# A change to a kernel

A Trainium2 kernel in Tile. Each change is traced through the code before it is run; then its result is given, and at the end why.

## The inputs

From the reference program:

~~~python
D_MODEL = 1024
BATCH = 1
SEQ = 256
DEPTH = 1
GRID_W = 64
CTX_LEN = 256
HEAD_DIM = 64
N_Q_HEADS = 8
N_KV_HEADS = 2
Q_PER_KV = N_Q_HEADS // N_KV_HEADS
ATTN_WIDTH = N_Q_HEADS * HEAD_DIM
KV_WIDTH = N_KV_HEADS * HEAD_DIM
WINDOW = 128
BLOCK = 128
ROPE_BASE = 10000.0
ROPE_PAIRS = HEAD_DIM // 4
CONV_WIDTH = D_MODEL // 2
CONV_K = 3
PEER_HEADS = 8
PEER_KEY_DIM = 256
PEER_N_KEYS = 128
PEER_N_EXPERTS = PEER_N_KEYS * PEER_N_KEYS
PEER_TOPK = 16
PEER_CHUNK = 128
N_MOD = 6
EPS = 1e-6
NEG_INF = -1e30
PROJ_SIZES = (ATTN_WIDTH, KV_WIDTH, KV_WIDTH, CONV_WIDTH, CONV_WIDTH, CONV_WIDTH, D_MODEL, D_MODEL)
PROJ_WIDTH = sum(PROJ_SIZES)
PROJ_SPLITS = tuple(int(s) for s in np.cumsum(PROJ_SIZES)[:-1])
KV_START = ATTN_WIDTH
KV_END = ATTN_WIDTH + 2 * KV_WIDTH
CHUNK = 64
N_META = 16
Q_BLOCK = 128
MLA_HEADS = 8
MLA_Q_RANK = 384
MLA_KV_RANK = 256
MLA_NOPE = 128
MLA_ROPE = 64
MLA_V = 128
ROPE_HALF = MLA_ROPE // 2
ROPE_THETA = 10000.0
GLA_HEADS = 4
GLA_DV = D_MODEL
def setup_inputs(seed=0):
    out = dict(first_inputs(seed))
    for name, value in second_inputs(seed + 1).items():
        if name != "x":
            out[name + "_2"] = value
    return out
def setup_inputs(seed=0):
    import zlib
    import numpy as np
    out = dict(_drawn_inputs(seed))
    spreads = {}
    factors = {'attn_sink': 5.771,
     'mla_q_norm_2': 8.0,
     'mla_kv_norm_2': 7.13,
     'qn_nope_2': 8.0,
     'qn_pe_2': 8.0,
     'kn_nope_2': 8.0,
     'kn_pe_2': 8.0,
     'gla_norm_2': 30.064,
     'gla_b_a_2': 3.889,
     'norm_ffn_2': 8.0}
    for name, (base, spread) in spreads.items():
        noise = np.random.default_rng([zlib.crc32(name.encode()), seed]).standard_normal(out[name].shape)
        drawn = base * np.exp(spread * noise) if base else spread * noise
        out[name] = jnp.asarray(drawn.astype(out[name].dtype))
    for name, factor in factors.items():
        out[name] = (out[name] * factor).astype(out[name].dtype)
    return out
~~~

## The kernel

This version passes the check below. Parts that the changes do not touch are left out, as marked.

~~~python
from contextlib import ExitStack
import numpy as np
import concourse.bass as bass
import concourse.tile as tile
from concourse import mybir
F32 = mybir.dt.float32
F32R = mybir.dt.float32r
F16 = mybir.dt.float16
U32 = mybir.dt.uint32
AF = mybir.ActivationFunctionType
ALU = mybir.AluOpType
AX = mybir.AxisListType
# ... lines 13 to 15 left out
D = 1024
KC = 8
T = 256
META = 16
# ... lines 20 to 22 left out
class Stream:
    def __init__(self, nc, pool, order, raw_bufs=4, part_bufs=3):
        self.nc, self.pool, self.order = nc, pool, order
        self.raw_bufs, self.part_bufs = raw_bufs, part_bufs
        self.loaded, self.ready, self.pos = [], [], 0
        self.extra, self.turn = None, 0
        self.lag, self.rest = False, None
        self.guests, self.lent, self.home = [], 0, 0
    def load_to(self, n):
        while len(self.loaded) < min(n, len(self.order)):
            _, _, src, raw_only = self.order[len(self.loaded)]
            f = src.shape[1]
            if self.guests:
                t = self.guests.pop(0)()
            else:
                t = self.pool.tile([128, 1024], F32, name="raw", tag="raw", bufs=self.raw_bufs)
            self.nc.sync.dma_start(t[:, :f], src)
            self.loaded.append((t, f))
    def split_to(self, n):
        nc = self.nc
        while len(self.ready) < min(n, len(self.order)):
            k = len(self.ready)
            self.load_to(k + 1)
            t, f = self.loaded[k]
            self.loaded[k] = None
            kind, use, _, raw_only = self.order[k]
            if raw_only:
# ... lines 50 to 59 stand in the diff
                    nc.vector.tensor_sub(lo[:, :f], t[:, :f], hi[:, :f].bitcast(F32)), self.load_to(k + self.ahead()))
                self.ready.append((hi, lo))
                if self.lag:
# ... lines 63 to 68 stand in the diff
        if self.rest is not None:
            rest, self.rest = self.rest, None
            rest()
    def get(self, kind):
        while self.order[self.pos][3]:
            self.split_to(self.pos + 1)
            self.pos += 1
        assert self.order[self.pos][0] == kind, (self.order[self.pos][0], kind)
        self.split_to(self.pos + 1)
        if self.pos == len(self.ready) - 1:
            self.late()
        hi, lo = self.ready[self.pos]
        self.ready[self.pos] = None
        self.pos += 1
        return hi, lo
    def slots(self):
        return self.part_bufs + (self.extra is not None)
    def advance(self, limit=9):
        ahead, n = 0, self.pos
        while ahead < min(self.slots(), limit) and n < len(self.order):
            if not self.order[n][3]:
                ahead += 1
            n += 1
        self.split_to(n)
def program(tc, A, upto=99):
    nc = tc.nc
    ctx = ExitStack()
    with ctx:
        ctx.enter_context(tc.manual_schedule())
        const = ctx.enter_context(tc.tile_pool(name="const", bufs=1))
        wpool = ctx.enter_context(tc.tile_pool(name="wpool", bufs=1))
        Build(tc, nc, A, const, wpool).run(upto)
class Build:
    def __init__(self, tc, nc, A, const, wpool):
        self.tc, self.nc, self.A, self.const = tc, nc, A, const
        self.order, self.tasks, self.since, self.short = [], [[], []], 0, 4
        self.stream = Stream(nc, wpool, self.order)
        self.plan()
        self.cc = self.load("cc")
# ... lines 108 to 116 left out
        self.hh = const.tile([128, KC, T], F32R, name="hh")
        self.hl = const.tile([128, KC, T], F32R, name="hl")
# ... lines 119 to 126 left out
    def want(self, kind, name, n=None, use=None):
        ap = self.A[name]
        for i in range(ap.shape[0]) if n is None else n:
            self.order.append((kind, use, ap[i], use is not None))
    def spawn(self, g, late=0):
        if next(g, self) is not self:
            self.tasks[late].append(g)
    def step(self):
        for late in range(2):
            now, self.tasks[late] = self.tasks[late], []
            now = [g for g in now if next(g, self) is not self]
            self.tasks[late] = now + self.tasks[late]
    def flush(self):
        while self.tasks[0] or self.tasks[1]:
            self.step()
    def mm3(self, out, parts, first=True, last=True):
        n = len(parts)
        for i, ((sh, sl), (mh, ml)) in enumerate(parts):
# ... lines 145 to 147 left out
    def mm(self, ps, kind, i, xh, xl, width=T, nk=KC, per=1, cache={}):
        if i % per == 0:
            self.stream.advance()
            cache[kind] = tuple(w[:, :per * nk * 128].rearrange("p (a k n) -> p a k n", a=per, k=nk)
                                for w in self.stream.get(kind))
        wh, wl = cache[kind]
        p = ps.tile([128, width], F32, name="pz", tag="mm", bufs=3)
        self.mm3(p[:, :width], [((wh[:, i % per, k, :], wl[:, i % per, k, :]), (xh[:, k, :width], xl[:, k, :width]))
                                for k in range(nk)])
        self.since += nk
        if self.since >= self.short:
            self.since = 0
            self.step()
        return p[:, :width]
    def split(self, hi, lo, src, copy=None):
        (copy or self.nc.scalar.copy)(hi, src)
        self.nc.vector.tensor_sub(lo, src, hi.bitcast(F32))
    def sums(self, out, sq, first, last, weight=None):
        w = (self.one if weight is None else weight).to_broadcast([128, 128])
        self.nc.tensor.matmul(out, w, sq, start=first, stop=last)
    def use_exp(self):
        self.nc.scalar.preload_act_table_set("natural_log_exp_and_others")
    def inv_root(self, out, sums, scale, eps=None):
        eps = self.eps if eps is None else eps
        self.nc.scalar.activation(out, sums, AF.Ln, bias=eps[:out.shape[0]], scale=scale)
        self.nc.scalar.activation(out, out, AF.Exp, scale=-0.5)
    def front(self, kind, p, xh, xl, width=T):
        n = len(p)
        w = [[t.rearrange("p (k n) -> p k n", k=KC) for t in self.stream.get(kind)] for _ in range(n)]
        for k in range(KC):
            for j in range(n):
                for i in range(2):
                    self.nc.tensor.matmul(p[j], w[j][i][:, k, :], xh[:, k, :width], start=k == i == 0, stop=False,
                                          skip_group_check=True)
        for j in range(n):
            for k in range(KC):
                self.nc.tensor.matmul(p[j], w[j][0][:, k, :], xl[:, k, :width], start=False, stop=k == KC - 1,
                                      skip_group_check=True)
            self.step()
            yield p[j]
            self.stream.advance(self.stream.slots() - n + 1 + j)
    def spread(self, ps, cols, w, tag):
        p = ps.tile([128, 512], F32, name="pb", tag=tag)
        for tt in range((w + 127) // 128):
            m = min(128, w - tt * 128)
            c = cols(tt, m)
            n = 128 // len(c)
            for a, one in enumerate(c):
                self.nc.tensor.matmul(p[a * n:a * n + n, tt * 128:tt * 128 + m], one.to_broadcast([m, n]),
                                      self.ident[:m, :m], start=True, stop=True)
        return p[:, :w]
    def run(self, upto):
        self.block1_pre()
        if upto <= 1:
            return
        with self.tc.tile_pool(name="ps", bufs=1, space=PSUM) as self.ps:
            self.rest_of_it(upto)
    def rest_of_it(self, upto):
        self.peer("1")
        if upto <= 2:
            return
        self.block2_pre()
        if upto <= 3:
# ... lines 211 to 218 stand in the diff
            self.want("mod", "w_mod_b", [i for _, i in zip(range(n), mod)], self.mod_b)
        for i in range(28):
            if i == 3:
                self.want("kv", "w_in_kv")
            self.want("z", "w_in_z", [i])
            beside(i >= 13 or i == 8)
        for kind, name in (("co", "w_conv_out"), ("ao", "w_attn_out")):
            for i in range(4):
                self.want(kind, name, [i])
                beside(kind == "co")
        for i in range(8):
            self.want("mix", "w_mix_out", [i])
            beside(2 <= i < 6)
        self.want("pq1", "pw_q1")
        self.want("u1", "u1")
        for i in range(128):
            self.want("v1", "v1", [i])
            beside(i >= 70 and i % 6 == 0)
        assert next(mod, None) is None
        self.want("gq", "w2_gq", (0, 1))
        for kind in ("cq", "ckv", "kpe"):
            self.want(kind, "w2_" + kind)
        self.mixed = []
        light = [("uq", i) for i in range(6)] + [("ukv", i) for i in range(4)]
        for kind, i in [("gk", i) for i in range(4)] + [("gq", 2), ("gq", 3)] + [(k, i) for k in ("gv", "gg") for i in range(8)]:
            self.mixed += [(kind, i)] + light[:1]
            light = light[1:]
        for kind, i in self.mixed:
            self.want(kind, "w2_" + kind, [i])
        for kind in ("ga", "om", "gb", "og", "ow"):
            self.want(kind, "w2_" + kind)
        self.want("pq2", "pw_q2")
        self.want("u2", "u2")
        self.want("v2", "v2")
    def mod_b(self, t):
# ... lines 254 to 256 left out
        c = self.cc[:, k, 0:1]
# ... lines 258 to 260 left out
        else:
            self.nc.vector.scalar_tensor_tensor(self.macc, t, c, self.macc, op0=ALU.mult, op1=ALU.add)
        if k == KC - 1:
            self.spawn(self.mod_cols(n, self.macc))
    def mod_cols(self, n, acc):
        nc = self.nc
        yield
        yield
        p = self.mod_tile(1)
        for j in range(8):
            nc.tensor.matmul(p[:, j:j + 1], acc[:, j * 128:j * 128 + 128], self.one, start=True, stop=True)
        yield
        m = self.mod2[:, n * 8:n * 8 + 8]
        nc.vector.tensor_add(m, p, m)
        if n == 2:
            nc.vector.scalar_tensor_tensor(self.a2, m, 1.0, self.n12[:, 1, :], op0=ALU.add, op1=ALU.mult)
        if n == 3:
            nc.vector.tensor_scalar(m, m, 1.0 / SCALE, None, op0=ALU.mult)
    def block1_pre(self):
        tc, nc, A, const, spawn = self.tc, self.nc, self.A, self.const, self.spawn
        with ExitStack() as es:
            pool = self.pool1 = es.enter_context(tc.tile_pool(name="pre1", bufs=1))
            ps = self.ps1 = es.enter_context(tc.tile_pool(name="ps1", bufs=1, space=PSUM))
            xT = self.res
            stream = self.stream
            own = lambda: stream.pool.tile([128, 1024], F32, name="raw", tag="raw", bufs=stream.raw_bufs)
# ... lines 287 to 296 stand in the diff
            self.ident = self.load("ident")
            self.mod2 = const.tile([128, 32], F32, name="mod2")
            self.a2 = const.tile([128, KC], F32, name="a2")
            self.g2 = self.mod2[:, 24:32]
            self.mod_bn = 0
            self.mod_tile = lambda i: (
                pool.tile([128, 1024], F32, name="macc", bufs=2) if i == 0 else
                ps.tile([128, 8], F32, name="pmc", tag="mm", bufs=3))
            self.stream.extra = pool
            cc = self.cc
            nc.scalar.activation(cc, cc, AF.Silu)
            self.use_exp()
            c4 = pool.tile([128, KC, 4], F32R, name="c4")
            self.split(c4[:, :, 0:2], c4[:, :, 2:4], cc, nc.vector.tensor_copy)
            pr = [ps.tile([128, 2, 512], F32, name="pm0", tag="S", bufs=1)]
            pr = [pr[0][:4, j, :] for j in range(2)] + [ps.tile([128, 512], F32, name="pm%d" % j, tag="pt", bufs=2)[:4]
# ... lines 313 to 331 stand in the diff
            def norm(half, src, n):
                sq = pool.tile([128, KC, T], F32, name="sq")
                p = None
                for k in range(0, KC + n, n):
                    if k < KC:
                        nc.scalar.activation(sq[:, k:k + n, :], src[:, k:k + n, :], AF.Square)
                    if k:
                        p = p or ps.tile([128, T], F32, name="pst", tag="mm", bufs=3)
                        for j in range(k - n, k):
                            self.sums(p[:, :T], sq[:, j, :], j == 0, j == KC - 1)
                    yield
                r = pool.tile([128, T], F32, name="rs")
# ... lines 344 to 373 stand in the diff
            wmask = self.load("wmask", pool)
# ... lines 375 to 390 stand in the diff
                    nc.vector.scalar_tensor_tensor(ctxT[:, k, :], ctxT[:, k, :], a1[:, k, 1:2], self.rc, op0=ALU.mult,
                                                   op1=ALU.mult)
                    nc.scalar.activation(hh[:, k, T:], ctxT[:, k, :], AF.Identity, bias=mod[:, k, 1:2])
                    if k % 4 == 3:
                        yield
                for k in range(KC):
                    nc.vector.scalar_tensor_tensor(hl[:, k, T:], ctxT[:, k, :], mod[:, k, 1:2],
                                                   hh[:, k, T:].bitcast(F32), op0=ALU.add, op1=ALU.subtract)
            spawn(context())
            kh = pool.tile([128, 2, 2 * T], F32R, name="kh")
            kl = pool.tile([128, 2, 2 * T], F32R, name="kl")
            for g in range(2):
                nc.gpsimd.memset(kl[64 - 64 * g:128 - 64 * g, g, :].bitcast(F32), 0.0)
            both = ((0, slice(0, 64), slice(64, 128)), (1, slice(64, 128), slice(0, 64)))
            kT = pool.tile([128, T], F32, name="kT")
            vT = pool.tile([128, 2 * T], F32, name="vT", tag="PT", bufs=2)
            v = pool.tile([128, 4, 128], F32, name="v")
            qT = pool.tile([128, 4, T], F32, name="qT")
            def rotate(w, src):
                nc.scalar.copy(w, src)
                yield
                p = ps.tile([128, T], F32, name="prot", tag="pt", bufs=2)
                nc.tensor.matmul(p, rot, w, start=True, stop=True)
                yield
                t = pool.tile([128, T], F32, name="rtmp", tag="nt", bufs=3)
# ... lines 416 to 418 left out
            def values(half, src):
                t = vT[:, half * T:half * T + T]
                nc.scalar.copy(t, src)
                yield
                p = ps.tile([128, 2, 128], F32, name="pvt", tag="mm", bufs=3)
                for j in range(2):
                    nc.tensor.transpose(p[:, j, :], t[:, j * 128:(j + 1) * 128], self.ident)
                yield
                nc.scalar.copy(v[:, 2 * half:2 * half + 2, :], p)
            def queries():
                for b in range(4):
                    for g, own, other in both:
                        nc.scalar.copy(qs[own, b, g, :], qT[own, b, :])
# ... lines 432 to 434 left out
            def key(half, k):
                ks = slice(half * T, half * T + T)
                if not half:
# ... lines 438 to 440 left out
                for g, own, other in both:
                    nc.scalar.copy(kh[own, g, ks], k[own])
                    nc.scalar.copy(kh[other, g, ks], k[own])
# ... lines 444 to 447 left out
            for b, p in enumerate(self.front("q", [p2[:, 0, :T], p2[:, 1, :T]], hh, hl)):
                spawn(rotate(qT[:, b, :], p))
            for b in (2, 3):
                spawn(rotate(qT[:, b, :], self.mm(ps, "q", b, hh, hl)))
            def keys_values():
                for i in range(2):
                    self.stream.advance()
                    w = [t.rearrange("p (k n) -> p k n", k=KC) for t in self.stream.get("kv")]
                    for half in range(2):
                        s = slice(half * T, half * T + T)
                        p = ps.tile([128, T], F32, name="pkv", tag="mm", bufs=3)
                        self.mm3(p, [((w[0][:, k, :], w[1][:, k, :]), (hh[:, k, s], hl[:, k, s])) for k in range(KC)])
                        self.step()
                        spawn(values(half, p) if i else key(half, p))
            ah = pool.tile([128, 4, T], F32R, name="ah", tag="ah")
            al = pool.tile([128, 4, T], F32R, name="al", tag="al")
            def attend(b, qt):
                ts = slice(qt * 128, qt * 128 + 128)
                S = ps.tile([128, 2, 512], F32, name="S", tag="S", bufs=1)
# ... lines 467 to 471 left out
                nc.vector.tensor_tensor(S[:, :, far], S[:, :, far],
                                        wmask[:, qt, None, :].to_broadcast([128, 2, 128]), op=ALU.add)
# ... lines 474 to 480 left out
                P = pool.tile([128, 2, 512], F32, name="P", tag="P", bufs=2)
                for g in range(2):
                    nc.scalar.activation(P[:, g, :], S[:, g, :], AF.Exp, bias=st[:, 1, g:g + 1], scale=0.125,
# ... lines 484 to 489 left out
                for g in range(2):
                    nc.scalar.activation(P[:, g, :], P[:, g, :], AF.Copy, scale=st[:, 3, g:g + 1])
                yield
                pts = []
                for g in range(2):
                    pt = ps.tile([128, 512], F32, name="ppt", tag="pt", bufs=2)
                    for j in range(4):
                        nc.tensor.transpose(pt[:, j * 128:(j + 1) * 128], P[:, g, j * 128:(j + 1) * 128], self.ident)
# ... lines 498 to 500 left out
                for g in range(2):
                    nc.scalar.copy(PT[:, g].rearrange("p a b -> p (a b)"), pts[g])
# ... lines 503 to 514 left out
            def more():
                if at[0] in (0, 3, 6, 9, 12, 14, 17, 19):
                    spawn(attend(*units.pop(0)))
# ... lines 518 to 522 left out
            for c in range(4):
                if c == 1:
                    keys_values()
                    qs = pool.tile([128, 4, 2, T], F32R, name="qs", tag="ctxT")
                    spawn(queries())
                gc = pool.tile([128, T], F32, name="gc")
                nc.scalar.copy(gc, self.mm(ps, "z", 0, hh, hl))
                if c > 1:
                    more()
                nc.vector.tensor_mul(gcu[:, 1:T + 1], self.mm(ps, "z", 0, hh, hl), gc)
                cv = pool.tile([128, T], F32, name="cv")
                nc.scalar.activation(cv, gcu[:, 0:T], AF.Copy, scale=convw[:, c, 0:1])
                for j in (1, 2):
                    nc.vector.scalar_tensor_tensor(cv, gcu[:, j:j + T], convw[:, c, j:j + 1], cv, op0=ALU.mult,
                                                   op1=ALU.add)
                if c > 1:
                    more()
                nc.vector.tensor_mul(cv, self.mm(ps, "z", 0, hh, hl), cv)
# ... lines 541 to 543 left out
            sg = pool.tile([128, 16, T], F32, name="sg", tag="xn")
            for i in range(16):
                nc.scalar.activation(sg[:, i, :], self.mm(ps, "z", i, hh, hl), AF.Tanh, scale=0.5)
# ... lines 547 to 549 left out
            nc.vector.tensor_scalar(self.gf2, self.gf2, EPS, None, op0=ALU.add)
            mix = pool.tile([128, KC, T], F32, name="mix", tag="sq")
            mh, ml = self.hh, self.hl
            for i in range(8):
                nc.vector.scalar_tensor_tensor(mix[:, i, :], sg[:, 8 + i, :], 1.0, self.mm(ps, "co", i, ch, cl, T, 4, 2),
                                               op0=ALU.add, op1=ALU.mult)
                more()
            while left[0]:
                self.step()
# ... lines 559 to 561 left out
            nc.vector.tensor_scalar(g1, self.mod2[:, 0:8], 0.5, None, op0=ALU.mult)
            def gated(i, p):
                t = pool.tile([128, T], F32, name="mt", tag="nt", bufs=3)
                nc.vector.scalar_tensor_tensor(t, sg[:, i, :], 1.0, p, op0=ALU.add, op1=ALU.mult)
                nc.vector.tensor_add(mix[:, i, :], mix[:, i, :], t)
                yield
                nc.scalar.copy(mh[:, i, :], mix[:, i, :])
# ... lines 569 to 571 left out
            for i in range(8):
                spawn(gated(i, self.mm(ps, "ao", i, ah, al, T, 4, 2)))
            self.flush()
            self.short = 4
            self.residual(pool, ps, "mix", mh, ml, lambda i, p: nc.vector.scalar_tensor_tensor(
                xT[:, i, :], p, g1[:, i:i + 1], xT[:, i, :], op0=ALU.mult, op1=ALU.add),
                self.a2, self.mod2[:, 8:16], ("sq", "h1h"))
    def residual(self, pool, ps, kind, mh, ml, add, gain, shift, tags):
        nc = self.nc
        sq = pool.tile([128, KC, T], F32, name="sq2", tag=tags[0])
        t = pool.tile([128, KC, T], F32, name="nts", tag=tags[1])
        pss = ps.tile([128, T], F32, name="pss", tag="o", bufs=1)
        def after(i, p):
            add(i, p)
            if i < 7:
                yield
            nc.scalar.activation(sq[:, i, :], self.res[:, i, :], AF.Square)
            nc.scalar.activation(t[:, i, :], self.res[:, i, :], AF.Copy, scale=gain[:, i:i + 1])
            if i % 2 and i < 7:
                yield
                nc.vector.tensor_add(sq[:, i, :], sq[:, i, :], sq[:, i - 1, :])
            yield
            if i % 2 or i == 6:
                self.sums(pss, sq[:, i, :], i == 1, i == 7)
        self.stream.advance()
        for i, p in enumerate(self.front(kind, [ps.tile([128, T], F32, name="pz", tag="mm", bufs=3)], mh, ml)):
            self.spawn(after(i, p))
        for i in range(1, 8):
            if i == 3:
                self.stream.extra = None
            self.spawn(after(i, self.mm(ps, kind, i, mh, ml)))
        self.stream.advance(2)
        self.flush()
        r = pool.tile([128, T], F32, name="rn")
        self.inv_root(r, pss, 1.0 / D)
        for k, n in ((0, 1), (1, 1), (2, 2), (4, 2), (6, 2)):
            nc.vector.tensor_mul(t[:, k:k + n, :], t[:, k:k + n, :], r[:, None, :].to_broadcast([128, n, T]))
            if shift is None:
                nc.scalar.copy(self.hh[:, k:k + n, :], t[:, k:k + n, :])
            else:
                for j in range(k, k + n):
                    nc.scalar.activation(self.hh[:, j, :], t[:, j, :], AF.Identity, bias=shift[:, j:j + 1])
        if shift is None:
            for k in range(0, KC, 4):
                nc.vector.tensor_sub(self.hl[:, k:k + 4, :], t[:, k:k + 4, :], self.hh[:, k:k + 4, :].bitcast(F32))
        else:
            for k in range(KC):
                nc.vector.scalar_tensor_tensor(self.hl[:, k, :], t[:, k, :], shift[:, k:k + 1],
                                               self.hh[:, k, :].bitcast(F32), op0=ALU.add, op1=ALU.subtract)
        self.stream.advance()
    def peer(self, b):
        tc, nc, const = self.tc, self.nc, self.const
        with ExitStack() as es:
            cpool = es.enter_context(tc.tile_pool(name="cb" + b, bufs=1))
            ps = self.ps
            def pair(i):
# ... lines 628 to 631 left out
                nc.scalar.copy(h, c)
# ... lines 633 to 637 left out
            if 1:
                acc = [[ps.tile([128, 512], F32, name="acc%d" % (2 * tt + dh), **G[2 * tt + dh]) for dh in range(2)]
                       for tt in range(2)]
                if b == "1":
# ... lines 642 to 644 left out
                    self.spawn(self.normed_meta(ps, t[:, T:]))
# ... lines 646 to 648 left out
                def products(i, tt, v, c, halves=(0, 1)):
                    c, ts = c[i % 2], slice(tt * 128, tt * 128 + 128)
                    for n, (st, mv) in enumerate(((c[0], v[0]), (c[0], v[1]), (c[1], v[0]))):
                        for dh in halves:
                            nc.tensor.matmul(acc[tt][dh], st[:, ts], mv[:, dh * 512:dh * 512 + 512],
                                             start=i == n == 0, stop=i == 127 and n == 2, skip_group_check=True)
                if b == "2":
                    turned = cb[:, 0:8, :].rearrange("p i t -> p (i t)").rearrange("p (a d) -> p a d", a=2)
                for i in range(126):
                    v = self.stream.get("v" + b)
                    if i % 2 == 0:
                        c = nxt
                    for tt in range(2):
                        products(i, tt, v, c)
                    if i % 2 == 0:
                        nxt = pair(i + 2)
                    if b == "2" and i == 16:
                        self.spawn(self.turn(ps, turned))
                    self.step()
                    self.stream.advance(9 if i < 125 else 2)
                self.flush()
                v = [self.stream.get("v" + b) for _ in range(2)]
                self.stream.advance(1)
                end = self.leave1(cb, ps, acc) if b == "1" else self.leave2(acc, turned)
                for dh in range(2):
                    for tt in range(2):
                        for i in (126, 127):
                            products(i, tt, v[i - 126], nxt, (dh,))
                        next(end)
                for _ in range(2):
                    next(end, None)
                self.stream.advance()
# ... lines 681 to 683 left out
    def normed_meta(self, ps, t):
        nc = self.nc
        m, sq = (t[:, a * KC * META:][:, :KC * META].rearrange("p (k t) -> p k t", k=KC) for a in range(2))
# ... lines 687 to 691 left out
        nc.scalar.activation(sq, m, AF.Square)
        yield
        p = ps.tile([128, META], F32, name="pstm", tag="o")
        for k in range(KC):
            self.sums(p, sq[:, k, :], k == 0, k == 7)
        yield
        self.inv_root(rm, p, 1.0 / D)
        sh = [128, KC, META]
        nc.vector.tensor_tensor(m, m, self.gains[:, 8:16, None].to_broadcast(sh), op=ALU.mult)
        nc.vector.tensor_tensor(m, m, rm[:, None, :].to_broadcast(sh), op=ALU.mult)
    def leave1(self, cb, ps, acc):
        nc, x = self.nc, self.res
        self.use_exp()
        sq = cb[:, 16:24, :]
# ... lines 706 to 708 left out
        def copy(n):
            (nc.vector.tensor_copy, nc.scalar.copy)[n % 2](y[:, n, :], acc[n % 2][n // 2])
        def turn(n):
            for q in range(2):
                if n % 2 == 0:
                    back[n // 2 * 2 + q] = ps.tile([128, 2, T], F32, name="back", tag="mm", bufs=3)
                o = back[n // 2 * 2 + q]
                for j in range(2):
                    d = (2 * q + j) * 128
                    nc.tensor.transpose(o[:, j, n % 2 * 128:n % 2 * 128 + 128], y[:, n, d:d + 128], self.ident)
        def chunk(k):
            if k < KC:
                nc.vector.scalar_tensor_tensor(x[:, k, :], back[k // 2][:, k % 2, :], self.mod2[:, 24 + k:25 + k],
                                               x[:, k, :], op0=ALU.mult, op1=ALU.add)
                nc.scalar.activation(sq[:, k, :], x[:, k, :], AF.Square)
                nc.scalar.activation(self.hh[:, k, :], x[:, k, :], AF.Copy, scale=self.ggx[:, k:k + 1])
            if 0 < k <= KC:
                j = k - 1
                nc.vector.scalar_tensor_tensor(self.hl[:, j, :], x[:, j, :], self.ggx[:, j:j + 1],
                                               self.hh[:, j, :].bitcast(F32), op0=ALU.mult, op1=ALU.subtract)
            if k > 1:
                j = k - 2
                self.sums(p, sq[:, j, :], j == 0, j == KC - 1, self.gf2[:, j:j + 1])
            if k == KC + 1:
                self.inv_root(self.r12, p, 1.0 / D, self.eps2)
        for n in range(4):
            copy(n)
            if n:
                turn(n - 1)
# ... lines 738 to 744 left out
        turn(3)
# ... lines 746 to 750 left out
    def turn(self, ps, out):
        for tt in range(2):
            for q in range(2):
                p = ps.tile([128, 512], F32, name="pt", tag="o")
                for j in range(4):
                    self.nc.tensor.transpose(p[:, j * 128:j * 128 + 128],
                                             self.res[:, 4 * q + j, tt * 128:tt * 128 + 128], self.ident)
                yield
                self.nc.scalar.copy(out[:, tt, q * 512:q * 512 + 512], p)
                yield
    def leave2(self, acc, x):
        for n in range(4):
            tt, dh = n % 2, n // 2
            o = x[:, tt, dh * 512:dh * 512 + 512]
            self.nc.vector.scalar_tensor_tensor(o, acc[tt][dh], 1.0 / SCALE, o, op0=ALU.mult, op1=ALU.add)
            self.nc.sync.dma_start(self.A["out"][:, tt, dh * 512:dh * 512 + 512], o)
            yield
    def peer_act(self, b, cpool, ps, cb, pair):
        nc, spawn = self.nc, self.spawn
# ... lines 770 to 773 left out
        S = rows_of(96, 16).rearrange("p (a h n) -> p a h n", a=2, n=128)
# ... lines 775 to 781 left out
        nc.vector.tensor_copy(iota2, iota[:, :, None].to_broadcast([128, 128, 2]))
        seen, rows, have = [0], [0], [0]
        def choose():
            off = [0]
            def take(shape, dt=F32):
# ... lines 787 to 794 left out
                names = " ".join("abcd"[:len(shape) - 1])
# ... lines 796 to 803 left out
            for h in range(8):
# ... lines 805 to 825 left out
                for tt in range(2):
                    ts = top[tt][0]
                    V.tensor_tensor(cand[:, tt], ts[:, h, 0, :, None].to_broadcast([128, 16, 16]),
                                    ts[:, h, 1, None, :].to_broadcast([128, 16, 16]), op=ALU.add)
# ... lines 830 to 846 left out
            for tt in range(2):
# ... lines 848 to 852 left out
                nc.vector.tensor_tensor(g, bs, bs[:, :, 0:1].to_broadcast([128, 8, 16]), op=ALU.subtract)
# ... lines 854 to 865 left out
                for q in range(2):
                    for h0 in (0, 4):
                        hs = slice(h0, h0 + 4)
                        nc.vector.tensor_tensor(oh, iota2[:, None, None, 0:16, 0].to_broadcast(sh),
                                                af[:, q, hs, :, None].to_broadcast(sh), op=ALU.is_equal)
                        yield 1.1
                        nc.vector.tensor_tensor(oh, oh, tf[:, hs, q, None, :].to_broadcast(sh), op=ALU.mult)
# ... lines 873 to 877 left out
                nc.vector.tensor_tensor(g, g, sm[:, :, None].to_broadcast([128, 8, 16]), op=ALU.mult)
                yield 0.5
                p = ps.tile([128, 3, 128], F32, name="pl", tag="o")
                for q, src in enumerate((ij[:, 0], ij[:, 1], g)):
                    middle.append(lambda q=q, src=src: nc.tensor.transpose(
                        p[:, q, :], src.rearrange("p a b -> p (a b)"), self.ident))
                yield None
                ts = slice(tt * 128, tt * 128 + 128)
                nc.scalar.copy(lists[:, 0:2, ts], p[:, 0:2, :])
                nc.scalar.activation(gates[:, ts], p[:, 2, :], AF.Copy, scale=SCALE)
                hi = take([128, 64]).bitcast(F16)
                nc.scalar.activation(hi, p[:, 2, :], AF.Copy, scale=SCALE)
                nc.vector.tensor_sub(lists[:, 2, ts], gates[:, ts], hi)
                yield 0.5
        def groups():
            TG = 4
            sh = [128, TG // 2, 128, 2]
            def of(q, t0):
                l = lists[:, q, t0:t0 + TG].rearrange("p (g s) -> p g s", s=2)
                return l[:, :, None, :].to_broadcast(sh)
            def hot(t0, q):
                o = cpool.tile(sh, F16, name="o" + "ij"[q], bufs=1 + q)
                nc.vector.tensor_tensor(o, iota2[:, None].to_broadcast(sh), of(q, t0), op=ALU.is_equal)
                return o
            def weigh(t0, oi):
                w = cpool.tile([128, 2] + sh[1:], F16, name="w", bufs=2)
                for j in range(TG):
                    nc.scalar.activation(w[:, 0, j // 2, :, j % 2], oi[:, j // 2, :, j % 2], AF.Copy,
                                         scale=gates[:, t0 + j:t0 + j + 1])
                nc.vector.tensor_tensor(w[:, 1], oi, of(2, t0), op=ALU.mult)
                return hot(t0, 1), w
            def use(t0, p):
# ... lines 910 to 912 left out
                copies = [(c[:, n:, :], pk[:, n:, :])] if n < 128 else []
# ... lines 914 to 925 left out
            copies = []
            for t0 in range(0, T, TG):
# ... lines 928 to 934 left out
                copies = use(t0, p)
# ... lines 936 to 953 left out
        hh, hl = self.hh, self.hl
# ... lines 955 to 968 left out
        def tile_mm(kind):
            wh, wl = (w.rearrange("p (k n) -> p k n", k=KC) for w in self.stream.get(kind))
# ... lines 971 to 999 left out
        self.stream.lag, rest = True, None
# ... lines 1001 to 1020 left out
        self.stream.lag = False
# ... lines 1022 to 1026 left out
    def block2_pre(self):
        tc, nc, A, const, spawn = self.tc, self.nc, self.A, self.const, self.spawn
        with ExitStack() as es:
# ... lines 1030 to 1049 left out
            def mm(*a, **k):
# ... lines 1051 to 1071 left out
            def end_of_first():
                sq = pool.tile([128, KC, T], F32, name="sq", tag="at")
# ... lines 1074 to 1089 left out
            def latent(kind, nt, width, gain, raw, h, l):
                xh, xl = (self.hh, self.hl) if width == T else (nh, nl)
                rl = pool.tile([128, L2], F32, name="rsl", bufs=2)[:, :width]
                sq = pool.tile([128, 2, L2], F32, name="sql", tag="P", bufs=2)
# ... lines 1094 to 1149 left out
            turn, ready = [0], [False]
            def head(p, dst, gain, weights, count, then=None):
                n, w = dst.shape
                sq = pool.tile([128, L2], F32, name="sqh", tag="nt", bufs=3)[:n, :w]
# ... lines 1154 to 1224 left out
            scale = 192.0 ** -0.5
# ... lines 1226 to 1229 left out
            def attend(h):
                parts = (slice(288, 432), slice(0, 272))
                S = bank("S2", "S", 2)
# ... lines 1233 to 1244 left out
                P = pool.tile([128, 432], F32, name="P2", tag="P", bufs=2)
                nc.vector.memset(P[:, 272:288], 0.0)
                for q in range(2):
                    nc.scalar.activation(P[:, parts[q]], S[:, parts[q]], AF.Exp, bias=st[:, 1, q:q + 1],
                                         scale=scale, accum_out=st[:, 2, q:q + 1])
# ... lines 1250 to 1275 left out
            at = pool.tile([128, 4 * 640], F32, name="at")
# ... lines 1277 to 1345 left out
            parts = []
            def gla_head(h, o, bh):
# ... lines 1348 to 1354 left out
                sq = pool.tile([128, 2, T], F32, name="sqo", tag="P", bufs=2)
# ... lines 1356 to 1373 left out
            half = pool.tile([128, 2], F32, name="half")
# ... lines 1375 to 1465 left out
def layouts(i):
# ... lines 1467 to 1474 left out
    pos = np.arange(256)
# ... lines 1476 to 1554 left out
def kernel(**inputs):
# ... lines 1556 to 1559 left out
    A = {}
    for name, a in arrays.items():
        A[name] = nc.dram_tensor(name, a.shape, mybir.dt.from_np(a.dtype), kind="ExternalInput").ap()
    A["out"] = nc.dram_tensor("out", (128, 2, D), F32, kind="ExternalOutput").ap()
# ... lines 1564 to 1568 left out
~~~

## The check

Each version is built for the chip and then run in the instruction-level simulator with its race detector on. The run must end, and the outputs must be finite and agree with the reference within bounds. A version can fail by a data race, a semaphore race, a deadlock, NaN or inf, wrong values, a read of memory that it has not written, or a refusal by the build. The simulator fills memory that was never written with NaN and refuses most reads of bytes that still belong to an earlier tile. Tile gives a tile its slot at its first write; tiles of one tag take their slots in the order in which the code first writes them, while other ready work may be reordered; a deadlock over slots is found when the kernel is built. The race detector takes semaphore waits and drains, with what follows from them, as order. Queue order serves between TensorE's matmuls and transposes, except in the row-tile case below; on another engine it does not order a compute instruction's write after an earlier compute instruction's read, whatever the distance. It also counts as data races, when nothing orders them, two engines on one PSUM bank and 32-partition quadrant, reads included; two matmuls from different row tiles of one tiling mode into one bank and quadrant; and two Pool instructions in which different Q7 cores both read or both write the same 16 partitions, the cores being counted from each operand's start partition. A wait on an engine's compute instruction covers its earlier compute instructions. Most reads of SBUF or PSUM bytes last written under another tensor's name are refused, padding included.

## Change 1, to the kernel above

~~~diff
--- before.py
+++ after.py
@@ -50,10 +50,7 @@
                 use(t)
                 self.ready.append(None)
             else:
-                self.turn = (self.turn + 1) % self.slots()
-                pool, bufs = (self.pool, self.part_bufs) if self.turn < self.part_bufs else (self.extra, 1)
-                hi = pool.tile([128, 1024], F32R, name="whi", tag="whi", bufs=bufs)
-                lo = pool.tile([128, 1024], F32R, name="wlo", tag="wlo", bufs=bufs)
+                hi, lo = self.room()
                 nc.scalar.copy(hi[:, :f], t[:, :f])
                 self.late()
                 self.rest = lambda t=t, hi=hi, lo=lo, f=f, k=k: (
@@ -63,6 +60,10 @@
                     continue
                 self.late()
             self.load_to(k + self.ahead())
+    def room(self):
+        self.turn = (self.turn + 1) % self.slots()
+        pool, bufs = (self.pool, self.part_bufs) if self.turn < self.part_bufs else (self.extra, 1)
+        return [pool.tile([128, 1024], F32R, name=n, tag=n, bufs=bufs) for n in ("whi", "wlo")]
     def ahead(self):
         return self.raw_bufs + self.lent * (len(self.loaded) < self.home)
     def late(self):
@@ -211,8 +212,7 @@
             return
         self.peer("2")
     def plan(self):
-        self.want("mod", "w_mod_a", range(15))
-        self.want("mod", "w_mod_a", [15], lambda t: self.mod_last(t))
+        self.want("mod", "w_mod_a")
         self.want("q", "w_in_q")
         mod = iter([n * 8 + k for n in (0, 2, 1, 3) for k in range(8)])
         def beside(n):
@@ -287,10 +287,9 @@
             room = lambda tag: (lambda: pool.tile([128, 1024], F32, name="raw", tag=tag))
             ring = [own] * 4 + [room(tag) for tag in ("ah", "al", "ch", "cl")]
             stream.guests, stream.lent, stream.home = (ring * 2)[:16], 4, 20
-            stream.load_to(4)
+            stream.load_to(8)
             for k in (0, 4):
                 nc.sync.dma_start(xT[:, k:k + 4, :], A["xT"][:, k:k + 4, :])
-            stream.load_to(8)
             ctxT = pool.tile([128, KC, T], F32, name="ctxT", tag="ctxT")
             bmod = self.bmod = self.load("b_mod", pool)
             n12 = self.n12 = self.load("n12", pool)
@@ -313,19 +312,6 @@
                                                         for j in (2, 3)]
             rows = pool.tile([4, 2048], F32, name="rows", tag="h1l")
             pm = ps.tile([128, 16, 4], F32, name="pmc", tag="o", bufs=1)
-            def columns(half):
-                for j in (2 * half, 2 * half + 1):
-                    nc.scalar.copy(rows[:, j * 512:j * 512 + 512], pr[j])
-                yield
-                if half == 0:
-                    yield
-                    yield
-                for j in range(8 * half, 8 * half + 8):
-                    nc.tensor.transpose(pm[:, j, :], rows[:, j * 128:j * 128 + 128], self.ident[:4, :4])
-                yield
-                m, s = mod[:, 8 * half:8 * half + 8, :], pm[:, 8 * half:8 * half + 8, :]
-                nc.vector.tensor_add(m, s[:, :, 0:2], m)
-                nc.vector.tensor_add(m, m, s[:, :, 2:4])
             mod = pool.tile([128, 16, 2], F32, name="modc")
             a1 = pool.tile([128, KC, 2], F32, name="a1")
             xn = pool.tile([128, 16, T], F32, name="xn")
@@ -344,30 +330,90 @@
                 self.inv_root(r, p[:, :T], 1.0 / D)
                 yield
                 self.rc = r
-            def mod_last(t):
-                for j in range(2):
-                    nc.tensor.matmul(pr[2 + j][:2], cc[:, KC - 1, :], t[:, j * 512:j * 512 + 512], start=False, stop=True,
-                                     skip_group_check=True)
-            self.mod_last = mod_last
-            for i in range(15):
-                if i == 6:
-                    spawn(norm(0, xT, 4))
-                wh, wl = self.stream.get("mod")
+            plain = (10, 14, 15)
+            pc = ps.tile([128, 8, 2], F32, name="pmr", tag="mm", bufs=3)
+            kept = {}
+            def parts(*tiles):
+                for i in tiles:
+                    kept[i] = (hi, lo) = stream.room()
+                    t = stream.loaded[i][0]
+                    nc.scalar.copy(hi, t)
+                    nc.vector.tensor_sub(lo, t, hi.bitcast(F32))
+                    free(i)
+            def free(i):
+                stream.loaded[i] = None
+                stream.load_to(next((j for j in range(16) if stream.loaded[j]), 16) + 8)
+            def products(i, js=range(8)):
                 half, k = divmod(i, 8)
+                if i in plain:
+                    t = stream.loaded[i][0]
+                    for j in js:
+                        nc.tensor.matmul(pc[:, j, :], t[:, j * 128:j * 128 + 128], cc[:, k, :],
+                                         start=i == plain[0] and j == 0, stop=i == plain[-1], skip_group_check=True)
+                    if js[-1] == 7:
+                        free(i)
+                    return
+                wh, wl = kept.pop(i)
                 for j in range(2):
                     s, o = slice(j * 512, j * 512 + 512), pr[2 * half + j]
                     nc.tensor.matmul(o, c4[:, k, :], wh[:, s], start=k == 0, stop=False, skip_group_check=True)
-                    nc.tensor.matmul(o[:2], c4[:, k, 0:2], wl[:, s], start=False, stop=k == KC - 1,
+                    nc.tensor.matmul(o[:2], c4[:, k, 0:2], wl[:, s], start=False, stop=i in (7, 13),
                                      skip_group_check=True)
-                self.step()
-                if i == 5:
-                    nc.vector.tensor_copy(mod, bmod[:, 0:16, None].to_broadcast([128, 16, 2]))
-                    nc.vector.tensor_scalar(mod[:, 8:, :], mod[:, 8:, :], 1.0, None, op0=ALU.add)
-                    nc.vector.tensor_copy(self.mod2, bmod[:, 16:48])
-                if i == KC - 1:
-                    spawn(columns(0))
-                self.stream.advance(14 - i if i < 14 else 2)
-            spawn(columns(1))
+            def copies(half, *engines):
+                for j, copy in enumerate(engines):
+                    copy(rows[:, (2 * half + j) * 512:][:, :512], pr[2 * half + j])
+            def turned(half):
+                for j in range(8 * half, 8 * half + 8):
+                    nc.tensor.transpose(pm[:, j, :], rows[:, j * 128:j * 128 + 128], self.ident[:4, :4])
+            def join(half):
+                m, s = mod[:, 8 * half:8 * half + 8, :], pm[:, 8 * half:8 * half + 8, :]
+                nc.vector.tensor_add(m, s[:, :, 0:2], m)
+                nc.vector.tensor_add(m, m, s[:, :, 2:4])
+            def scaled(*chunks):
+                for k in chunks:
+                    nc.vector.scalar_tensor_tensor(xn[:, k, :], xT[:, k, :], n12[:, 0, k:k + 1], rx, op0=ALU.mult,
+                                                   op1=ALU.mult)
+            sq = pool.tile([128, KC, T], F32, name="sq")
+            rx = pool.tile([128, T], F32, name="rs")
+            px = ps.tile([128, T], F32, name="pst", tag="mm", bufs=3)
+            parts(0, 1, 2, 3)
+            for i in range(4):
+                products(i)
+                parts(i + 4)
+            for k in (0, 4):
+                nc.scalar.activation(sq[:, k:k + 4, :], xT[:, k:k + 4, :], AF.Square)
+            nc.vector.tensor_copy(mod, bmod[:, 0:16, None].to_broadcast([128, 16, 2]))
+            nc.vector.tensor_scalar(mod[:, 8:, :], mod[:, 8:, :], 1.0, None, op0=ALU.add)
+            nc.vector.tensor_copy(self.mod2, bmod[:, 16:48])
+            for i in range(4, 8):
+                products(i)
+            copies(0, nc.vector.tensor_copy, nc.vector.tensor_copy)
+            parts(8, 9)
+            for k in range(KC):
+                self.sums(px, sq[:, k, :], k == 0, k == KC - 1)
+            self.inv_root(rx, px, 1.0 / D)
+            parts(11)
+            turned(0)
+            products(8)
+            products(10)
+            products(9)
+            join(0)
+            scaled(0, 1)
+            parts(12, 13)
+            products(11)
+            products(12)
+            products(14)
+            products(13)
+            scaled(*range(2, KC))
+            stream.ready, stream.pos = [None] * 16, 16
+            stream.split_to(17)
+            copies(1, nc.scalar.copy, nc.vector.tensor_copy)
+            products(15, range(4))
+            turned(1)
+            products(15, range(4, 8))
+            join(1)
+            nc.vector.tensor_add(mod[:, 8:, :], mod[:, 8:, :], pc)
+            stream.split_to(18)
             nc.sync.dma_start(ctxT, A["ctxT"])
             rope = self.load("rope1", pool)
             rot = self.load("rot1", pool)
@@ -375,16 +421,16 @@
             sinks = self.load("sink", pool)
             convw = self.load("conv_w", pool)
             self.gains = self.load("gains2")
-            self.flush()
-            nc.vector.tensor_tensor(a1, mod[:, 8:16, :], n12[:, 0, :, None].to_broadcast([128, KC, 2]), op=ALU.mult)
             hh = pool.tile([128, KC, 2 * T], F32R, name="h1h")
             hl = pool.tile([128, KC, 2 * T], F32R, name="h1l", tag="h1l")
             for k in range(KC):
-                nc.vector.scalar_tensor_tensor(xn[:, k, :], xT[:, k, :], a1[:, k, 0:1], self.rc, op0=ALU.mult, op1=ALU.mult)
-                nc.scalar.activation(hh[:, k, :T], xn[:, k, :], AF.Identity, bias=mod[:, k, 0:1])
-            for k in range(KC):
-                nc.vector.scalar_tensor_tensor(hl[:, k, :T], xn[:, k, :], mod[:, k, 0:1], hh[:, k, :T].bitcast(F32),
-                                               op0=ALU.add, op1=ALU.subtract)
+                nc.scalar.activation(hh[:, k, :T], xn[:, k, :], AF.Identity, bias=mod[:, k, 0:1],
+                                     scale=mod[:, 8 + k, 0:1])
+                nc.vector.tensor_scalar(xn[:, 8 + k, :], xn[:, k, :], mod[:, 8 + k, 0:1], mod[:, k, 0:1], op0=ALU.mult,
+                                        op1=ALU.add)
+            for k in range(0, KC, 2):
+                nc.vector.tensor_sub(hl[:, k:k + 2, :T], xn[:, 8 + k:10 + k, :], hh[:, k:k + 2, :T].bitcast(F32))
+            nc.vector.tensor_tensor(a1, mod[:, 8:16, :], n12[:, 0, :, None].to_broadcast([128, KC, 2]), op=ALU.mult)
             def context():
                 yield from norm(1, ctxT, KC)
                 for k in range(KC):
~~~

### Trace

**Step 1. Hunks, in order.**
- `Stream`: allocation of `whi`/`wlo` moves into `room()`, with the same tags, shapes and turn rule.
- `plan`: all `w_mod_a` tiles become ordinary entries and `mod_last` goes.
- Prologue: `load_to(8)` comes before the `xT` DMAs.
- `columns` is removed.
- The mod loop is replaced by `parts`, `free`, `products`, `copies`, `turned`, `join`, `scaled`. New tiles are `pc` (tag `mm`), `px` (tag `mm`), `sq` and `rx`. `stream.loaded`, `ready` and `pos` are handled by hand.
- Tail: `hh` comes from `xn` with scale and bias, `xn[:, 8 + k]` holds the full value, and `hl` is subtracted in pairs. `a1` moves down.

**Step 2. Do the `whi`/`wlo` slots suffice?**
There are three in `wpool` and one in `extra`. `turn` starts at 0.
- Tiles 0, 1, 2, 3 take turns 1, 2, 3, 0: pool, pool, extra, pool.
- `products(0)` pops tile 0, then `parts(4)` takes turn 1 and needs tile 0's pair. Its matmuls already stand earlier.
- Tiles 5, 6, 7 follow 1, 2, 3. Tiles 8 and 9 follow 4 and 5, and tile 11 (extra) follows 6.
- Tile 12 follows 7. Tile 13 follows 8, whose `products(8)` stands before `parts(12, 13)`.
- Stream entry 16 follows 9 and entry 17 follows 11, both already multiplied.

The pairs fit at every call.

**Step 3. Are the sums right?**
Half 0 uses tiles 0 to 7 in `pr[0]` and `pr[1]`, with start at k=0 and stop at 7. Half 1 uses 8, 9, 11, 12, 13 in `pr[2]` and `pr[3]`, starting at 8 and stopping at 13, which is issued last. Tiles 10, 14 and 15 go to `pc` with `cc[:, 2]`, `cc[:, 6]`, `cc[:, 7]`. That makes 16 distinct contributions.

In `pc`, start is set only for i=10, j=0. The Trainium skill's PSUM page says this clears the bits of the whole bank in the written quadrants. Columns j=1..7 then overwrite at i=10, and tiles 14 and 15 add. This is its "`first_mm` only on the first matmul" idiom with disjoint columns.

`join(1)` adds `pr`'s share, and `nc.vector.tensor_add(mod[:, 8:, :], mod[:, 8:, :], pc)` adds the rest on a matching [128, 8, 2]. The arithmetic is complete.

**Step 4. PSUM tags.**
`S` takes 2 banks, `pt` 2, `o` 1 and `mm` 3, making 8. Before the tail only `px` and `pc` hold `mm`, so two of three are used. `pm` in `o` is written by `turned(0)`, read by `join(0)`, then written by `turned(1)`. It is one tensor, so the same-bank accesses are tracked. Nothing collides.

**Step 5. New operands in the tail.**
`xn` has 16 chunks, so `xn[:, 8 + k]` reaches 15. `tensor_scalar` takes two fp32 [128, 1] scalars. The value is x·n12·r·s + shift, as before. `scaled(0, 1)` and `scaled(*range(2, KC))` write all eight chunks, and `rx` is written by `inv_root` before either. `a1` is still written before `context()` is spawned. `rows` (tag `h1l`) has its last read in `turned(1)`, ahead of `hl`. All bytes read have writers.

**Step 6. Which raw slot does each load use?**
`(ring * 2)[:16]` gives tiles 0–3 own, 4–7 in `ah`/`al`/`ch`/`cl`, 8–11 own, 12–15 guests. From entry 16 on everything is own: `bufs=self.raw_bufs`, which is 4.

The rule is now `stream.load_to(next((j for j in range(16) if stream.loaded[j]), 16) + 8)`:
- `free(0)`: first left is 1, `load_to(9)`. Tile 8 takes tile 0's slot.
- `free(7)`: `load_to(16)`. Tile 15 takes tile 7's guest slot.
- `free(8)`, `free(9)`: up to 18 loaded. Entries 16 and 17 take the slots of 8 and 9.
- `free(11)`: first left is 10, still 18.
- `free(10)`: first left is 12, `load_to(20)`. Entries 18 and 19 take the slots of 10 and 11, both already read.

Up to here every load follows the reads that release its slot, and the index never leaves the list.

**Step 7. Does the rule stop at 20?**
The old path had `self.lent * (len(self.loaded) < self.home)` with `home` 20. At k=12 it loaded to 20, and at k=13 it asked for only 17. `free` does not use `ahead()`.
- `free(12)` in `parts(12, 13)`: first left is 13, `load_to(21)`. Entry 20 is an own tile, but 16–19 hold all four slots, unread.
- `free(13)`: `load_to(22)`, so entry 21 wants 17's slot.
- `free(14)` in `products(14)`: first left is 15, `load_to(23)`, so entry 22 wants 18's slot.
- `free(15)`: none left, `load_to(24)`, so entry 23 wants 19's slot.

All four DMAs stand on `nc.sync` before the reads that free their slots.

**Step 8. Does each such wait resolve?**
Entry 20 waits for the split of 16, in `stream.split_to(17)`. That needs entry 16's data, already loaded, and the pair of tile 9. It resolves. Entry 21 waits for `split_to(18)`, which needs entry 17 and the Scalar and Vector work before it. That work reads `pc`, whose last tile 15 is already loaded, so this resolves too.

Entry 22 waits for the split of 18. The printed code after `split_to(18)` reaches it through `front("q", ...)`: two `get` calls take 16 and 17, and after the first yield `advance(4 - 2 + 1)` splits 18, 19 and 20. Before that stands `spawn(context())`, which runs `norm(1, ctxT, KC)` up to its first yield, including the ScalarE `Square` of `ctxT`. `ctxT` is filled by `nc.sync.dma_start(ctxT, A["ctxT"])`, after entries 22 and 23 on the same sync queue.

In code order the circle is:
- sync: DMA 22 waits for the ScalarE copy of 18;
- ScalarE: the copy of 18 stands behind `Square(ctxT)`;
- `Square(ctxT)` waits for the `ctxT` DMA;
- the `ctxT` DMA stands behind DMA 22 on sync.

The Trainium skill's DMA page says a semaphore wait for a DMA happens on the issuing sequencer before dispatch, so a blocked DMA 22 holds the `ctxT` DMA.

**Step 9. Could reordering open the circle?**
If the scheduler let `ctxT` pass the slotless DMA 22, entry 22 would simply load later and no value would change. The kernel runs under `tc.manual_schedule()`, which suggests written order per engine. The printed code also sizes its look-ahead to released slots, as in `self.stream.advance(self.stream.slots() - n + 1 + j)` and the `home` cap. The exact latitude of manual scheduling is not printed, and this is the remaining doubt.

**Step 10. Weighing.**
Arithmetic, PSUM flags, weight pairs and new operands close. The one open fault is the uncapped load in `free`, which asks for entries 20–23 in four occupied raw slots. Entry 22 closes a cycle with `ctxT`. The expected outcome is a slot deadlock reported at build. If slotless DMAs may be overtaken, the version would pass.

Verdict before the run: it deadlocks (chance of passing: 36 in 100).

### Result

The version deadlocked.

~~~text
DeadlockException: Deadlock detected!
Tile raw_299 (needed by I-300, InstDMACopy from kernel.py::39) is waiting for a slot of tag 'raw' (without tag= or offset=, a tile's tag is its name) of pool 'wpool' (bufs=4); all of that tag's slots are held by raw_259, raw_261, raw_275, raw_281.
If the tiles on a line above must be live at the same time, raise bufs= for their tag or give some of them another tag.
  line 1610, in kernel: with tile.TileContext(nc) as tc:
~~~

## Trying a fix

Step 8 found this circle. Recounting instructions gives raw_299 as entry 22, requested by free(14) through I-300; raw_259, raw_261, raw_275 and raw_281 are entries 18 to 21. The uncapped look-ahead in `free` needs the limit 20 held in `stream.home`.

~~~diff
--- before.py
+++ after.py
@@ -343,5 +343,5 @@
             def free(i):
                 stream.loaded[i] = None
-                stream.load_to(next((j for j in range(16) if stream.loaded[j]), 16) + 8)
+                stream.load_to(min(next((j for j in range(16) if stream.loaded[j]), 16) + 8, stream.home))
             def products(i, js=range(8)):
                 half, k = divmod(i, 8)
~~~

The cap leaves entries 16 to 19 in the four own slots. `split_to(18)` then requests only entry 20, after the split of 16; entries 21 and 22 follow the splits of 18 and 19, behind the `ctxT` DMA, so the circle is gone. No tile or byte is added. The remaining risk is a fault in the rewritten sums or the tail that the deadlock hid; the recount of pairs, banks and flags finds none. Chance of passing: 87 in 100.

The patched version passed the check.

The run confirms that the cap lets the build finish, with no further fault hidden behind it in the check; it was not run on a chip. The patch cures the fault for the check and adds no order beyond the wait for free slots. It gives up only the early requests for entries 20 to 23, and keeps the rest of the change. No other printed load needs mending. The exact circle through `ctxT` was not tested separately.

## Why change 1 failed

The deciding rule comes from the code and the message: a load written on the in-order queue before its slot's release must not also precede what that release needs. Before the change, `ahead()` dropped the lent look-ahead once `home` entries were loaded, so later loads were written behind the split that freed their slot.

On a chip. The build stops while the instructions are being ordered, so no program exists and nothing reaches a chip.

The trace in hindsight. The verdict was right, and steps 7 and 8 decided it: the missing cap, and entry 22 as the first load that cannot get a slot.

Step 10's "If slotless DMAs may be overtaken, the version would pass" was a guess about the scheduler. The result settles that this build did not escape. The exact circle through `ctxT` stays likely, since the message does not name it and lines just before `front("q", ...)` are left out.

To carry over. When a hand-written release replaces a capped prefetch, run the requested load count to its last call and compare it with the ring's slots. For each load beyond them, check whether the release needs, directly or through earlier work on another engine, a DMA written later on the same queue.
